# A change to a kernel

A Trainium2 kernel in Tile for eight cores. Each change is traced through the code before it is run; then its result is given, and at the end why.

## The inputs

From the reference program:

~~~python
D_MODEL = 1024
BATCH = 1
SEQ = 256
DEPTH = 2
HEAD_DIM = 128
MOBA_HEADS = 4
RET_HEADS = 4
MOBA_BLOCK = 256
MOBA_TOPK = 3
MOBA_QCHUNK = 32
RET_CHUNK = 128
CONV_WIDTH = 3
PEER_HEADS = 8
PEER_NKEYS = 128
PEER_NEXPERTS = PEER_NKEYS * PEER_NKEYS
PEER_TOPK = 16
PEER_DKEY = 256
PEER_TOKCHUNK = 128
ROPE_THETA = 10000.0
EPS = 1e-6
N_EVEN = (DEPTH + 1) // 2
N_ODD = DEPTH // 2
MOBA_W = MOBA_HEADS * HEAD_DIM
RET_W = RET_HEADS * HEAD_DIM
EVEN_SPLITS = (MOBA_W, MOBA_W, MOBA_W, RET_W, RET_W, RET_W, RET_W)
EVEN_IN = sum(EVEN_SPLITS)
EVEN_OUT_IN = MOBA_W + RET_W
kernel_name = "moba_retention_shortconv_peer_hybrid"
_drawn_inputs = setup_float32
def setup_float32(seed: int = 0) -> dict:
    key = jax.random.key(0)
    ks = jax.random.split(key, 16)
    f32 = jnp.float32
    nrm = lambda k, shape, sc: jax.random.normal(k, shape, f32) * sc
    return {
        "x": nrm(ks[0], (BATCH, SEQ, D_MODEL), 1.0),
        "norm_mix": 1.0 + nrm(ks[1], (DEPTH, D_MODEL), 0.02),
        "norm_ffn": 1.0 + nrm(ks[2], (DEPTH, D_MODEL), 0.02),
        "even_w_in": nrm(ks[3], (N_EVEN, D_MODEL, EVEN_IN), D_MODEL ** -0.5),
        "even_w_out": nrm(ks[4], (N_EVEN, EVEN_OUT_IN, D_MODEL), EVEN_OUT_IN ** -0.5),
        "odd_w_in": nrm(ks[5], (N_ODD, D_MODEL, 3 * D_MODEL), D_MODEL ** -0.5),
        "odd_conv": nrm(ks[6], (N_ODD, CONV_WIDTH, D_MODEL), CONV_WIDTH ** -0.5),
        "odd_w_out": nrm(ks[7], (N_ODD, D_MODEL, D_MODEL), D_MODEL ** -0.5),
        "peer_w_q": nrm(ks[8], (DEPTH, D_MODEL, PEER_HEADS * PEER_DKEY), D_MODEL ** -0.5),
        "peer_sub_keys": nrm(ks[9], (DEPTH, PEER_HEADS, 2, PEER_NKEYS, PEER_DKEY // 2), (PEER_DKEY // 2) ** -0.5),
        "peer_u": nrm(ks[10], (DEPTH, PEER_NEXPERTS, D_MODEL), D_MODEL ** -0.5),
        "peer_v": nrm(ks[11], (DEPTH, PEER_NEXPERTS, D_MODEL), 0.1),
        "final_norm": 1.0 + nrm(ks[12], (D_MODEL,), 0.02),
    }
def setup_float32(seed=0):
    import zlib
    import numpy as np
    out = dict(_drawn_inputs(seed))
    spreads = {}
    factors = {'norm_ffn': 5.115, 'final_norm': 2.886}
    for name, (base, spread) in spreads.items():
        noise = np.random.default_rng([zlib.crc32(name.encode()), seed]).standard_normal(out[name].shape)
        drawn = base * np.exp(spread * noise) if base else spread * noise
        out[name] = __import__('jax').numpy.asarray(drawn.astype(out[name].dtype))
    for name, factor in factors.items():
        out[name] = (out[name] * factor).astype(out[name].dtype)
    return out
def setup_inputs():
    return {k: jnp.asarray(v).astype(jnp.bfloat16) for k, v in setup_float32(0).items()}
~~~

## The kernel

This version passes the check below.

~~~python
import ml_dtypes
import numpy as np
import concourse.bass as bass
from concourse import mybir
F32 = mybir.dt.float32
BF = mybir.dt.bfloat16
U32 = mybir.dt.uint32
I32 = mybir.dt.int32
AF = mybir.ActivationFunctionType
OP = mybir.AluOpType
AX = mybir.AxisListType
RG = [list(range(8))]
CORES = ("core_a", "core_b", "hbm")
EPS = 1e-6
SCALE = 128 ** -0.5
def input_shard_spec():
    return {
        "even_w_out": (None, CORES, None),
        "odd_w_out": (None, CORES, None),
        "odd_conv": (None, None, CORES),
        "peer_w_q": (None, None, CORES),
        "peer_sub_keys": (None, CORES, None, None, None),
        "peer_u": (None, CORES, None),
        "peer_v": (None, CORES, None),
    }
def _tables():
    p = np.arange(128)
    t = np.arange(256)
    inv = 10000.0 ** (-np.arange(64, dtype=np.float32) / 64)
    ang = (t.astype(np.float32)[None, :] * inv[:, None].astype(np.float32)).astype(np.float64)
    cos, sin = np.cos(ang), np.sin(ang)
    rope = np.stack([np.concatenate([cos, cos], 0), np.concatenate([sin, -sin], 0)], 1)
    n = (np.arange(2)[None, :, None] * 128 + p[:, None, None])
    m = t[None, None, :]
    cmask = np.where(m <= n, 0.0, -1e30)
    dec = np.zeros((8, 128, 2, 256))
    flags = np.zeros((8, 128, 2))
    for c in range(8):
        if c < 4:
            flags[c, :, 0] = 1.0
        else:
            flags[c, :, 1] = 1.0
            g = 1.0 - 2.0 ** (-5.0 - (c - 4))
            dec[c] = np.where(m <= n, g ** np.maximum(n - m, 0) * SCALE, 0.0)
    percore = np.concatenate([dec.reshape(8, 128, 512), flags], 2)
    sel = (p[:, None, None] % 16 + 16 * np.arange(2)[None, :, None] == np.arange(32)[None, None, :])
    onesb = (p[:, None] % 32 == p[None, :] % 32) / 1024.0
    blk = (p[:, None, None] // 32 == np.arange(4)[None, :, None]) * np.ones((1, 1, 16))
    tsel = (p[:, None] % 32 == np.arange(32)[None, :])
    hm = (p[:, None, None] // 16 == np.arange(8)[None, :, None]) * np.ones((1, 1, 16))
    f = lambda a: np.ascontiguousarray(a.reshape(a.shape[0], -1), dtype=np.float32)
    cf = np.concatenate([f(rope), f(onesb)], 1)
    cb = np.concatenate(
        [f(np.eye(128)), f(sel), f(np.tile(t[None, :128], (128, 1))), f(blk), f(tsel), f(hm), f(cmask)], 1
    )
    return cf, cb.astype(ml_dtypes.bfloat16), percore.astype(np.float32)
def kernel(tc, ins, outs):
    nc = tc.nc
    out = outs[0]
    V, A, P, T = nc.vector, nc.scalar, nc.gpsimd, nc.tensor
    cf_np, cb_np, pc_np = _tables()
    cf_d = nc.inline_tensor(cf_np, name="cf")
    cb_d = nc.inline_tensor(cb_np, name="cb")
    pc_d = nc.inline_tensor(pc_np, name="pcc")
    pid = nc.partition_id()
    base = pid * 128 + (pid // 4) * 1024
    gbase = (pid % 4) * 128 + 3072
    with (
        tc.sbuf_pool(name="c", bufs=1) as cp,
        tc.sbuf_pool(name="tab", bufs=1) as tb,
        tc.sbuf_pool(name="w", bufs=1) as wp,
        tc.psum_pool(name="ps", bufs=2) as ps,
        tc.manual_schedule(engines={mybir.EngineType.SP}),
    ):
        def bank(tag, dt=F32):
            return ps.tile([128, 512 if dt == F32 else 1024], dt, name=tag, tag=tag)
        def sb(name, shape, dt=F32, tag=None, bufs=1):
            return wp.tile([128, *shape], dt, name=name, tag=tag or name, bufs=bufs)
        ld = nc.sync.dma_start
        idt = cp.tile([128, 128], BF, name="idt")
        ld(out=idt[:], in_=cb_d[:, 0:128])
        x_sb = sb("x_sb", [2, 1024], BF, tag="Gs", bufs=2)
        for a in range(2):
            ld(out=x_sb[:, a, :], in_=ins["x"][0][128 * a : 128 * a + 128, :])
        grow = wp.tile([35, 128], BF, name="grow", tag="grow")
        for j, src in enumerate((ins["norm_mix"][0], ins["norm_ffn"][0], ins["norm_mix"][1], ins["norm_ffn"][1])):
            nc.scalar.dma_start(out=grow[8 * j : 8 * j + 8, :], in_=src.rearrange("(k p) -> k p", p=128))
        nc.scalar.dma_start(out=grow[32:35, :], in_=ins["odd_conv"][0])
        win = cp.tile([128, 8, 4, 128], BF, name="win", tag="win")
        w0 = ins["even_w_in"][0]
        def wcols(off, n):
            return w0[:, bass.ds(off, n)].rearrange("(k p) c -> p k c", p=128)
        for s, o in ((0, 0), (1, 512), (2, 1024)):
            ld(out=win[:, :, s, :], in_=wcols(base + o, 128))
        cf = cp.tile([128, cf_np.shape[1]], F32, name="cf_sb")
        ld(out=cf[:], in_=cf_d[:, :])
        ld(out=win[:, :, 3, :], in_=wcols(gbase, 128))
        cb = cp.tile([128, cb_np.shape[1] - 128], BF, name="cb_sb")
        ld(out=cb[:], in_=cb_d[:, 128:])
        pcs = wp.tile([128, 514], F32, name="pcs", tag="iot8")
        ld(out=pcs[:], in_=pc_d[bass.ds(pid, 1)].rearrange("o p f -> (o p) f"))
        wo = [cp.tile([128, 1024], BF, name=nm) for nm in ("even_w_out", "odd_w_out")]
        xown = wp.tile([32, 1024], BF, name="xown", tag="part2")
        gfin = cp.tile([128, 256], BF, name="gfin")
        idb = idt[:]
        sel = cb[:, 0:64].rearrange("p (a t) -> p a t", a=2)
        iot = cb[:, 64:192]
        blk = cb[:, 192:256].rearrange("p (h a) -> p h a", h=4)
        tsel = cb[:, 256:288]
        hm = cb[:, 288:416].rearrange("p (h a) -> p h a", h=8)
        cmask = cb[:, 416:928].rearrange("p (a m) -> p a m", a=2)
        cosT = cf[:, 0:256]
        sinT = cf[:, 256:512]
        onesb = cf[:, 512:640]
        dec = pcs[:, 0:512].rearrange("p (a m) -> p a m", a=2)
        fm = pcs[:, 512:513]
        fr = pcs[:, 513:514]
        ones = cp.tile([128, 128], F32, name="ones")
        V.memset(ones[:], 1.0)
        onem = cp.tile([128, 128], BF, name="onem")
        V.memset(onem[:], 1.0 / 1024)
        gcol = cp.tile([128, 35], F32, name="gcol")
        gsf = gcol[:, 0:32].rearrange("p (j k) -> p j k", j=4)
        mhalf = cp.tile([128, 2], F32, name="mhalf")
        V.memset(mhalf[:], -0.5)
        tiny = cp.tile([128, 1], F32, name="tiny")
        idf = cp.tile([128, 128], F32, name="idf")
        uT = [[None] * 16, [None] * 16]
        vt = [[None] * 4, [None] * 4]
        un = [[None] * 8, [None] * 8]
        wqt = [None, None]
        chain = []
        def ldt(o, i, depth=3):
            ins_ = ld(out=o, in_=i).ins
            if len(chain) >= depth:
                tc.add_manual_dep(
                    ins_, chain[-depth].name, mybir.DependencyInfo(mybir.DependencyClass.Sync, mybir.DependencyReason.DATA),
                    reason="bounds the table loads an exchange queues behind",
                )
            chain.append(ins_)
        def load_u(l, c):
            src = ins["peer_u"][l].rearrange("(c i p) d -> c p i d", p=128, i=2)
            un[l][c] = tb.tile([128, 2, 1024], BF, name="un", tag="un", bufs=3)
            for i in range(2):
                ldt(un[l][c][:, i], src[c][:, i])
        def load_v(l, c):
            src = ins["peer_v"][l].rearrange("(c i p) d -> c p i d", p=128, i=4)
            vt[l][c] = tb.tile([128, 4, 1024], BF, name="v", tag="v", bufs=4)
            for i in range(4):
                ldt(vt[l][c][:, i], src[c][:, i])
        def load_wq(l):
            wqt[l] = tb.tile([128, 8, 256], BF, name=f"wq{l}")
            ldt(wqt[l][:], ins["peer_w_q"][l].rearrange("(k p) c -> p k c", p=128))
        def evac(o, i, on):
            if on is V:
                return V.tensor_copy(out=o, in_=i)
            return A.copy(out=o, in_=i)
        def after(first, done):
            if done is not None:
                tc.add_manual_dep(
                    first, done.name, mybir.DependencyInfo(mybir.DependencyClass.NoSync, mybir.DependencyReason.SCHED_ONLY),
                    reason="tables are prepared in the gaps of the main path",
                )
        def prep_u(l, i, done, on, edone=None):
            b_ = bank("tp", BF)
            for k in range(8):
                after(T.transpose(b_[:, 128 * k : 128 * k + 128], un[l][i // 2][:, i % 2, 128 * k : 128 * k + 128], idb).ins, done)
            uT[l][i] = tb.tile([128, 8, 128], BF, name="uT", tag="uT", bufs=24)
            after(evac(uT[l][i][:].rearrange("p a b -> p (a b)"), b_[:], on).ins, edone)
        upos = [0, 0]
        def prep_next(l, n, done=None, eng=(A,), edone=None):
            for e in range(n):
                if upos[l] < 16:
                    prep_u(l, upos[l], done, eng[e % len(eng)], edone)
                    upos[l] += 1
        kn = sb("kn", [4, 128], BF)
        ldt(kn[:], ins["peer_sub_keys"].rearrange("l h q n d -> n (l h q) d"))
        ld(out=wo[0][:], in_=ins["even_w_out"][0])
        ld(out=xown[:], in_=ins["x"][0][bass.ds(pid * 32, 32), :])
        for c in range(2):
            load_u(0, c)
        load_wq(0)
        for c in range(2, 8):
            load_u(0, c)
        for c in range(4):
            load_v(0, c)
        def warm(n, done=None):
            b_ = bank("h")
            for _ in range(n):
                after(T.matmul(b_[:], onem[:], onem[:].unsqueeze(1).to_broadcast([128, 4, 128]), start=True, stop=True).ins, done)
        def rsq(o, i, eng):
            eng.tensor_scalar(out=o, in0=i, scalar1=EPS, scalar2=None, op0=OP.add)
            P.tensor_tensor(out=o, in0=o, in1=mhalf[0 : o.shape[0], 0 : o.shape[-1]], op=OP.pow)
        with tc.manual_schedule(engines={mybir.EngineType.PE}):
            warm(8)
            gb = bank("tp", BF)
            T.transpose(gb[:, 0:35], grow[:], idb[0:35, 0:35])
            V.tensor_copy(out=gcol[:], in_=gb[:, 0:35])
            A.activation(out=tiny[:], in_=ones[:, 0:1], func=AF.Exp)
            ss = sb("ss", [2])
            junk = sb("junk", [256], BF, tag="hx0")
            xT0 = sb("xT0", [8, 256], BF, tag="xT")
            rs0 = sb("rs0", [2])
            for a in range(2):
                b_ = bank("tp", BF)
                for k in range(8):
                    T.transpose(b_[:, 128 * k : 128 * k + 128], x_sb[:, a, 128 * k : 128 * k + 128], idb)
                V.tensor_tensor(
                    out=xT0[:, :, 128 * a : 128 * a + 128], in0=b_[:].rearrange("p (k t) -> p k t", k=8),
                    in1=gsf[:, 0, :].unsqueeze(2).to_broadcast([128, 8, 128]), op=OP.mult,
                )
                jk = sb("jk", [1024], BF, tag="rec", bufs=2)
                A.activation(out=jk[:], in_=x_sb[:, a, :], func=AF.Square, scale=1.0 / 32, accum_out=ss[:, a : a + 1])
            rsq(rs0[:], ss[:], P)
            warm(3)
            rrow = bank("h")
            diag = sb("diag", [2, 128], tag="sg")
            csr = sb("csr", [2, 256], tag="O1", bufs=2)
            qk, qb2 = [], []
            for s in range(2):
                b_ = bank("r")
                qb2.append(b_)
                for a in range(2):
                    for k in range(8):
                        T.matmul(b_[:, 128 * a : 128 * a + 128], win[:, k, s, :], xT0[:, k, 128 * a : 128 * a + 128], start=k == 0, stop=k == 7)
                if s == 0:
                    for a in range(2):
                        V.tensor_scalar(out=diag[:, a, :], in0=idb, scalar1=rs0[:, a : a + 1], scalar2=None, op0=OP.mult)
                        T.matmul(rrow[:, 128 * a : 128 * a + 128], ones[:], diag[:, a, :], start=True, stop=True)
            vg = bank("g")
            vg3 = vg[:].rearrange("p (a c) -> p a c", a=2)
            v_sb = sb("v_sb", [2, 128], BF)
            gr = sb("gr", [2, 128], tag="O2", bufs=2)
            for a in range(2):
                for k in range(8):
                    mv = T.matmul(vg3[:, a, :], xT0[:, k, 128 * a : 128 * a + 128], win[:, k, 2:4, :].rearrange("p a b -> p (a b)"), start=k == 0, stop=k == 7)
        V.tensor_tensor(out=csr[:], in0=rrow[:, 0:256].unsqueeze(1).to_broadcast([128, 2, 256]), in1=cf[:, 0:512].rearrange("p (c t) -> p c t", c=2), op=OP.mult)
        for s in range(2):
            b_ = qb2[s]
            t1 = sb("t1", [256], tag="W", bufs=3)
            t2 = sb("t2", [256], tag="W", bufs=3)
            V.tensor_tensor(out=t1[:], in0=b_[:, 0:256], in1=csr[:, 0, :], op=OP.mult)
            for lo, hi in ((0, 64), (64, 0)):
                V.tensor_tensor(out=t2[lo : lo + 64, :], in0=b_[hi : hi + 64, 0:256], in1=csr[hi : hi + 64, 1, :], op=OP.mult)
            r_ = sb(f"qk{s}", [256], BF)
            V.tensor_tensor(out=r_[:], in0=t1[:], in1=t2[:], op=OP.add)
            qk.append(r_)
        for a in range(2):
            A.activation(out=v_sb[:, a, :], in_=vg3[:, a, 0:128], func=AF.Copy, scale=rs0[:, a : a + 1])
            A.activation(out=gr[:, a, :], in_=vg3[:, a, 128:256], func=AF.Copy, scale=rs0[:, a : a + 1])
        oT = sb("oT", [2, 8, 16], BF, tag="oT")
        st = [{}, {}]
        for a in range(2):
            M = 128 * (a + 1)
            st[a]["s"] = bank("r")
            T.matmul(st[a]["s"][:, 0:M], qk[0][:, 128 * a : 128 * a + 128], qk[1][:, 0:M], start=True, stop=True)
        kT = tb.tile([128, 4, 128], BF, name="kT")
        b_ = bank("tp", BF)
        for i in range(4):
            after(T.transpose(b_[:, 128 * i : 128 * i + 128], kn[:, i, :], idb).ins, mv.ins)
        A.copy(out=kT[:].rearrange("p a b -> p (a b)"), in_=b_[:, 0:512])
        for a in range(2):
            M = 128 * (a + 1)
            b_ = st[a]["s"]
            sm = sb("sm", [256], tag="W", bufs=3)
            V.tensor_tensor(out=sm[:, 0:M], in0=b_[:, 0:M], in1=cmask[:, a, 0:M], op=OP.add)
            nm = sb("nm", [1], bufs=2)
            V.tensor_reduce(out=nm[:], in_=sm[:, 0:M], axis=AX.X, op=OP.max)
            V.tensor_scalar(out=nm[:], in0=nm[:], scalar1=-SCALE, scalar2=None, op0=OP.mult)
            pe = sb("pe", [256], tag=("c", "hsq")[a])
            sum_ = sb("sum", [1], bufs=2)
            ex = A.activation(out=pe[:, 0:M], in_=sm[:, 0:M], func=AF.Exp, scale=SCALE, bias=nm[:], accum_out=sum_[:])
            st[a].update(pe=pe, sum=sum_)
        prep_next(0, 2, edone=ex.ins)
        sg = sb("sg_", [2, 128], tag="sg")
        A.activation(out=sg[:], in_=gr[:], func=AF.Tanh, scale=0.5)
        for a in range(2):
            M = 128 * (a + 1)
            p2 = sb("p2", [256], tag="W", bufs=3)
            V.tensor_tensor(out=p2[:, 0:M], in0=st[a]["s"][:, 0:M], in1=dec[:, a, 0:M], op=OP.mult)
            pb = sb("pb", [256], BF, tag="qhi", bufs=2)
            V.scalar_tensor_tensor(out=pb[:, 0:M], in0=st[a]["pe"][:, 0:M], scalar=fm, in1=p2[:, 0:M], op0=OP.mult, op1=OP.add)
            tpb = bank("tp", BF)
            for m in range(a + 1):
                T.transpose(tpb[:, 128 * m : 128 * m + 128], pb[:, 128 * m : 128 * m + 128], idb)
            pT = sb("pT", [256], BF, tag="qlo", bufs=2)
            V.tensor_copy(out=pT[:, 0:M], in_=tpb[:, 0:M])
            st[a]["pT"] = pT
        for a in range(2):
            rf = sb("rf", [1], bufs=2)
            V.reciprocal(out=rf[:], in_=st[a]["sum"][:])
            V.tensor_tensor(out=rf[:], in0=rf[:], in1=fm, op=OP.mult)
            st[a]["rf"] = rf
        V.scalar_tensor_tensor(out=sg[:], in0=sg[:], scalar=1.0, in1=gr[:], op0=OP.add, op1=OP.mult)
        for a in range(2):
            ob = bank("g")
            st[a]["o"] = ob
            for m in range(a + 1):
                T.matmul(ob[:, 0:128], st[a]["pT"][:, 128 * m : 128 * m + 128], v_sb[:, m, :], start=m == 0, stop=m == a)
            os_ = sb("os", [1], bufs=2)
            sq_ = A.activation(out=junk[:, 0:128], in_=ob[:, 0:128], func=AF.Square, scale=128**-0.5, accum_out=os_[:])
            rsq(os_[:], os_[:], P)
            st[a]["os"] = os_
        prep_next(0, 3, edone=sq_.ins)
        for a in range(2):
            os_ = st[a]["os"]
            V.tensor_scalar(out=os_[:], in0=os_[:], scalar1=fr, scalar2=0.5, op0=OP.mult, op1=OP.mult)
            ff = sb("ff", [128], tag="qb", bufs=2)
            V.tensor_scalar(out=ff[:], in0=sg[:, a, :], scalar1=os_[:], scalar2=st[a]["rf"][:], op0=OP.mult, op1=OP.add)
            og = sb("og", [128], BF, bufs=2)
            V.tensor_tensor(out=og[:], in0=st[a]["o"][:, 0:128], in1=ff[:], op=OP.mult)
            tpb = bank("tp", BF)
            T.transpose(tpb[:, 0:128], og[:], idb)
            V.tensor_copy(
                out=oT[:, :, 4 * a : 4 * a + 4, :].rearrange("p t s a -> p s t a"),
                in_=tpb[:, 0:128].rearrange("p (s t a) -> p s t a", s=4, t=2),
            )
        def exchange(*pairs, **kw):
            with tc.collective(replica_groups=RG, shared_outs=[d for d, _ in pairs], sems=len(pairs)) as cc:
                incs = [cc.remote_dma_broadcast_einops(d, s_, remote_sem=m, **kw) for (d, s_), m in zip(pairs, cc.sems)]
                for (d, _), m, n in zip(pairs, cc.sems, incs):
                    cc.wait_inc(m, n, acquire=[d])
        def scatter(*pairs):
            exchange(*pairs, rearrange="R (S a) x -> S (R a) x")
        def project_out(zT, w_):
            recs, parts, last = [], [], None
            for t in range(2):
                bb = [bank("r" if t == 0 else "g") for _ in range(2)]
                for d in range(2):
                    last = T.matmul(bb[d][:], zT[:, t].rearrange("p s a -> p (s a)"), w_[:, 512 * d : 512 * d + 512], start=True, stop=True)
                part = sb("part", [1024], BF, bufs=2)
                V.tensor_copy(out=part[:, 0:512], in_=bb[0][:])
                A.copy(out=part[:, 512:1024], in_=bb[1][:])
                recs.append(sb("rec", [1024], BF, bufs=2))
                parts.append(part)
            scatter(*[(r[:], p_[:]) for r, p_ in zip(recs, parts)])
            return recs, last.ins
        def add_T(recs, h_old):
            h = sb("hT", [8, 32], bufs=2)
            b_ = bank("tp")
            b3 = b_[:, 0:256].rearrange("p (k t) -> p k t", k=8)
            for t in range(2):
                for k in range(8):
                    T.matmul(b3[:, k, 16 * t : 16 * t + 16], recs[t][:, 128 * k : 128 * k + 128], sel[:, 0, 0:16], start=True, stop=True)
            V.tensor_tensor(out=h[:], in0=b3, in1=h_old, op=OP.add)
            return h
        def norm_T(h, j, lo):
            hg = sb("hg", [8, 32], tag="c")
            V.tensor_tensor(out=hg[:], in0=h[:], in1=gsf[:, j, :].unsqueeze(2).to_broadcast([128, 8, 32]), op=OP.mult)
            sq = sb("sq", [8, 32], BF, tag="hsq")
            A.activation(out=sq[:], in_=h[:], func=AF.Square)
            b_ = bank("tp")
            rv = b_[0:32, 0:1]
            for k in range(8):
                nd = T.matmul(rv, sq[:, k, :], onem[:, 0:1], start=k == 0, stop=k == 7)
            rc = sb("rc", [1])
            rsq(rc[0:32, :], rv, V)
            rd = sb("rd", [32])
            V.tensor_scalar(out=rd[0:32, :], in0=idt[0:32, 0:32], scalar1=rc[0:32, :], scalar2=None, op0=OP.mult)
            rw = b_[:, 32:64]
            nd = T.matmul(rw, ones[0:32, :], rd[0:32, :], start=True, stop=True)
            rwb = rw.unsqueeze(1).to_broadcast([128, 8, 32])
            xh = sb("xh", [8, 32], BF)
            V.tensor_tensor(out=xh[:], in0=hg[:], in1=rwb, op=OP.mult)
            xa = sb("xa", [8, 256], BF, tag="xT")
            f2 = lambda t: t[:].rearrange("p k t -> p (k t)")
            if not lo:
                exchange((xa[:], f2(xh)), repeat="R p f -> S p R f")
                return xa, None, nd.ins
            V.tensor_tensor(out=hg[:], in0=hg[:], in1=rwb, op=OP.mult)
            xl = sb("xl", [8, 32], BF)
            V.tensor_tensor(out=xl[:], in0=hg[:], in1=xh[:], op=OP.subtract)
            xal = sb("xal", [8, 256], BF)
            exchange((xa[:], f2(xh)), (xal[:], f2(xl)), repeat="R p f -> S p R f")
            return xa, xal, nd.ins
        def peer(l, xa_, xal):
            xa = xa_[:].rearrange("p r (k t a) -> p k t r a", k=8, t=2)
            hid = [sb("hid", [4, 2, 8, 16], BF, bufs=4) for _ in range(4)]
            hpos, pe_done, hbs, gelus = [0], [None], [], []
            def H(n):
                for _ in range(n):
                    i = hpos[0]
                    hpos[0] += 1
                    if i >= 16:
                        return
                    prep_next(l, max(0, i + 2 - upos[l]), pe_done[0])
                    if i % 2 == 0:
                        hbs.append(bank("r" if i // 2 in (2, 3) else "h"))
                    hb = hbs[-1]
                    for k in range(8):
                        m_ = T.matmul(hb[:, 256 * (i % 2) : 256 * (i % 2) + 256], uT[l][i][:, k, :], xa[:, k], start=k == 0, stop=k == 7)
                    pe_done[0] = m_.ins
                    if i % 2:
                        g_ = A.activation(
                            out=hid[i // 4][:, i % 4 - 1 : i % 4 + 1].rearrange("p i t r a -> p (i t r a)"),
                            in_=hb[:], func=AF.Gelu,
                        )
                        gelus.append(g_.ins)
            tvx = sb("tvx", [2, 2, 2, 16])
            ix = sb("ix", [2, 2, 16], U32)
            qb = {}
            for z_, src in enumerate((xa_, xal)):
                for p_ in (1, 0):
                    if z_ == 0:
                        qb[p_] = bank("r")
                    rhs = src[:].rearrange("p r (k t) -> p k r t", k=8)
                    for k in range(8):
                        T.matmul(qb[p_][:, 0:256], wqt[l][:, k, 128 * p_ : 128 * p_ + 128], rhs[:, k], start=z_ == 0 and k == 0, stop=z_ == 1 and k == 7)
            for p_ in (1, 0):
                q_ = qb[p_][:, 0:256].rearrange("p (r t a) -> p t r a", r=8, t=2)
                qh = sb("qh", [2, 8, 16], BF, tag="qhi", bufs=2)
                A.copy(out=qh[:], in_=q_)
                qlo = sb("qlo", [2, 8, 16], BF, tag="qlo", bufs=2)
                V.tensor_tensor(out=qlo[:], in0=q_, in1=qh[:], op=OP.subtract)
                scb = bank("g")
                for r in range(2):
                    for z_, qq in enumerate((qh, qlo)):
                        m_ = T.matmul(scb[:, 128 * r : 128 * r + 128], qq[:, r].rearrange("p r a -> p (r a)"), kT[:, 2 * l + p_, :], start=z_ == 0, stop=z_ == 1)
                pe_done[0] = m_.ins
                H(1)
                sc = sb("sc", [2, 128], tag="sc", bufs=2)
                A.copy(out=sc[:].rearrange("p a b -> p (a b)"), in_=scb[:, 0:256])
                for r in range(2):
                    s2 = sb("s2", [128], tag="s2", bufs=2)
                    tv = tvx[:, r, 0, p_]
                    V.max(out=tv[:, 0:8], in_=sc[:, r])
                    V.match_replace(out=s2[:], in_to_replace=tv[:, 0:8], in_values=sc[:, r], imm_value=-3e38)
                    V.max(out=tv[:, 8:16], in_=s2[:])
                    V.max_index(out=ix[:, r, p_, 0:8], in_max=tv[:, 0:8], in_values=sc[:, r])
                    V.max_index(out=ix[:, r, p_, 8:16], in_max=tv[:, 8:16], in_values=s2[:])
            top = sb("top", [2, 2, 1])
            V.tensor_copy(out=top[:], in_=tvx[:, :, 0, :, 0:1])
            V.tensor_tensor(out=tvx[:, :, 0], in0=tvx[:, :, 0], in1=top[:].to_broadcast([128, 2, 2, 16]), op=OP.subtract)
            V.tensor_copy(out=tvx[:, :, 1], in_=ix[:])
            ee = A.activation(out=tvx[:, :, 0], in_=tvx[:, :, 0], func=AF.Exp)
            e_done = ee.ins
            rcv = sb("rcv", [2, 2, 2, 16])
            scatter((rcv[:].rearrange("p t v q s -> p (t v q s)"), tvx[:].rearrange("p t v q s -> p (t v q s)")))
            et = rcv[:, :, 0]
            H(5)
            for g_ in gelus:
                after(g_, e_done)
            e_pos = len(gelus)
            H(1)
            ixf = sb("ixf", [2, 2, 16], BF)
            V.tensor_copy(out=ixf[:], in_=rcv[:, :, 1])
            LI = sb("LI", [2, 2, 128], BF)
            lay = bank("g")
            for r in range(2):
                V.tensor_tensor(
                    out=LI[:, r].rearrange("p v (h a) -> p v h a", h=8),
                    in0=ixf[:, r].unsqueeze(2).to_broadcast([128, 2, 8, 16]),
                    in1=hm.unsqueeze(1).to_broadcast([128, 2, 8, 16]), op=OP.mult,
                )
                for p_ in range(2):
                    o = 32 * p_ + 16 * r
                    T.matmul(lay[:, o : o + 16], LI[:, r, p_, :], sel[:, 0, 0:16], start=True, stop=True)
            las = sb("las", [2, 32], BF)
            A.copy(out=las[:].rearrange("p a b -> p (a b)"), in_=lay[:, 0:64])
            H(2)
            c_ = sb("c_", [2, 16, 16], tag="part2")
            for r in range(2):
                P.tensor_tensor(
                    out=c_[:, r], in0=et[:, r, 0, :].unsqueeze(2).to_broadcast([128, 16, 16]),
                    in1=et[:, r, 1, :].unsqueeze(1).to_broadcast([128, 16, 16]), op=OP.mult,
                )
            cd = sb("cd", [2, 54])
            o = 0
            for a0, na, nb in ((0, 1, 16), (1, 1, 8), (2, 2, 5), (4, 4, 3), (8, 8, 1)):
                V.tensor_tensor(
                    out=cd[:, :, o : o + na * nb].rearrange("p r (a b) -> p r a b", a=na),
                    in0=et[:, :, 0, a0 : a0 + na].unsqueeze(3).to_broadcast([128, 2, na, nb]),
                    in1=et[:, :, 1, 0:nb].unsqueeze(2).to_broadcast([128, 2, na, nb]), op=OP.mult,
                )
                o += na * nb
            tt = sb("tt", [2, 16])
            for r in range(2):
                V.max(out=tt[:, r, 0:8], in_=cd[:, r, :])
                V.match_replace(out=cd[:, r, :], in_to_replace=tt[:, r, 0:8], in_values=cd[:, r, :], imm_value=-1.0)
                V.max(out=tt[:, r, 8:16], in_=cd[:, r, :])
            z = sb("z", [2])
            V.tensor_reduce(out=z[:], in_=tt[:], axis=AX.X, op=OP.add)
            V.reciprocal(out=z[:], in_=z[:])
            tz = sb("tz", [2, 16], BF)
            cm = sb("cm", [2, 16, 16], BF)
            ct = sb("ct", [32, 16], BF)
            for r in range(2):
                V.scalar_tensor_tensor(out=cm[:, r], in0=c_[:, r], scalar=tt[:, r, 15:16], in1=c_[:, r], op0=OP.is_ge, op1=OP.mult)
                V.tensor_scalar(out=tz[:, r, :], in0=sel[:, 0, 0:16], scalar1=z[:, r : r + 1], scalar2=None, op0=OP.mult)
                L = sb("L", [16, 128], BF, tag="GT", bufs=2)
                V.tensor_tensor(
                    out=L[:].rearrange("p a (h b) -> p a h b", h=8),
                    in0=cm[:, r].unsqueeze(2).to_broadcast([128, 16, 8, 16]),
                    in1=hm.unsqueeze(1).to_broadcast([128, 16, 8, 16]), op=OP.mult,
                )
                if r == 0:
                    ctb = bank("r")
                for a in range(16):
                    o = 256 * r + 16 * a
                    T.matmul(ctb[:, o : o + 16], L[:, a, :], tz[:, r, :], start=True, stop=True)
                A.copy(out=ct[:, 16 * r : 16 * r + 16, :], in_=ctb[:, 256 * r : 256 * r + 256].rearrange("p (a t) -> p t a", a=16))
                H(1)
            gts = []
            for half in range(2):
                Gs = sb("Gs", [128, 16], BF, bufs=2)
                for g2 in range(2):
                    t0 = 16 * half + 8 * g2
                    O1 = sb("O1", [128, 8], BF, bufs=2)
                    O2 = sb("O2", [128, 8], BF, bufs=2)
                    Cb = sb("Cb", [8, 8, 16], BF, bufs=2)
                    for p_, o_ in ((1, O2), (0, O1)):
                        V.tensor_tensor(
                            out=o_[:], in0=iot8[:], in1=las[:, p_, t0 : t0 + 8].unsqueeze(1).to_broadcast([128, 128, 8]), op=OP.is_equal,
                        )
                    V.tensor_tensor(
                        out=Cb[:], in0=ct[:, t0 : t0 + 8, :].unsqueeze(2).to_broadcast([128, 8, 8, 16]),
                        in1=hm.unsqueeze(1).to_broadcast([128, 8, 8, 16]), op=OP.mult,
                    )
                    Ws = []
                    for g4 in range(2):
                        wb_ = bank("r")
                        for i in range(4):
                            T.matmul(wb_[:, 128 * i : 128 * i + 128], Cb[:, 4 * g4 + i].rearrange("p h a -> p (h a)"), O2[:, :, 4 * g4 + i], start=True, stop=True)
                        W = sb("W", [4, 128], BF, tag="W", bufs=3)
                        evac(W[:].rearrange("p a b -> p (a b)"), wb_[:], V if g4 == 0 else A)
                        Ws.append(W)
                    H(1)
                    for g4 in range(2):
                        gp = bank("g")
                        for i in range(4):
                            T.matmul(gp[:, 128 * i : 128 * i + 128], Ws[g4][:, i, :], O1[:, :, 4 * g4 + i], start=True, stop=True)
                        tl = 8 * g2 + 4 * g4
                        A.copy(out=Gs[:, :, tl : tl + 4].rearrange("p i t -> p t i"), in_=gp[:].rearrange("p (t i) -> p t i", t=4))
                    H(1)
                GT = sb("GT", [8, 16, 16], BF, bufs=2)
                exchange((GT[:].rearrange("p r i t -> p r (i t)"), Gs[:].rearrange("p (s i) t -> p s (i t)", s=8)), rearrange="R p S x -> S p R x")
                gts.append(GT)
            H(16)
            A.activation(out=tiny[:], in_=hid[3][:, 3, 1, 7, 15:16], func=AF.Exp)
            recs = []
            for t in range(2):
                for c in range(4):
                    V.tensor_tensor(
                        out=hid[c][:, :, t], in0=hid[c][:, :, t],
                        in1=gts[t][:, :, 4 * c : 4 * c + 4, :].rearrange("p r i a -> p i r a"), op=OP.mult,
                    )
                part = sb("part", [1024], BF, bufs=2)
                rec = sb("rec", [1024], BF, bufs=2)
                for d in range(2):
                    b_ = bank("r" if t == 0 else "g")
                    for i in range(16):
                        last = T.matmul(b_[:], hid[i // 4][:, i % 4, t].rearrange("p r a -> p (r a)"), vt[l][i // 4][:, i % 4, 512 * d : 512 * d + 512], start=i == 0, stop=i == 15)
                    o = 512 * d
                    V.tensor_copy(out=part[:, o : o + 256], in_=b_[:, 0:256])
                    A.copy(out=part[:, o + 256 : o + 512], in_=b_[:, 256:512])
                    scatter((rec[:, o : o + 512], part[:, o : o + 512]))
                recs.append(rec)
            return recs, last.ins
        recs, done = project_out(oT, wo[0])
        win1 = cp.tile([128, 8, 3, 128], BF, name="win1", tag="win")
        w1 = ins["odd_w_in"][0].rearrange("(k p) c -> p k c", p=128)
        for s in range(3):
            ldt(win1[:, :, s, :], w1[:, :, bass.ds(pid * 128 + 1024 * s, 128)])
        ldt(wo[1][:], ins["odd_w_out"][0])
        for q in range(4):
            ldt(gfin[32 * q : 32 * q + 32, :], ins["final_norm"][256 * q : 256 * q + 256].partition_broadcast(32))
        load_wq(1)
        for c in range(8):
            load_u(1, c)
        for c in range(4):
            load_v(1, c)
        hx0 = sb("hx0", [8, 32], BF)
        b_ = bank("tp", BF)
        for k in range(8):
            T.transpose(b_[:, 32 * k : 32 * k + 32], xown[:, 128 * k : 128 * k + 128], idb[0:32, 0:32])
        V.tensor_copy(out=hx0[:].rearrange("p k t -> p (k t)"), in_=b_[:, 0:256])
        V.tensor_copy(out=idf[:], in_=idb)
        iot8 = sb("iot8", [128, 8], BF)
        V.tensor_copy(out=iot8[:], in_=iot.unsqueeze(2).to_broadcast([128, 128, 8]))
        prep_next(0, 4, done, (A, V))
        h = add_T(recs, hx0[:])
        xa, xal, nd = norm_T(h, 1, True)
        prep_next(0, 7, nd, (A, V))
        with tc.manual_schedule(engines={mybir.EngineType.PE}):
            recs, done = peer(0, xa, xal)
        prep_next(1, 3, done, (A, V))
        h = add_T(recs, h[:])
        xa, _, nd = norm_T(h, 2, False)
        prep_next(1, 4, nd)
        cwf = gcol[:, 32:35]
        b1 = bank("r")
        b2 = bank("g")
        xn1 = xa[:].rearrange("p r (k t) -> p k r t", k=8)
        for s in (1, 2, 0):
            o = b1[:, 256 * s : 256 * s + 256] if s < 2 else b2[:, 0:256]
            for k in range(8):
                done = T.matmul(o, win1[:, k, s, :], xn1[:, k], start=k == 0, stop=k == 7)
        prep_next(1, 3, done.ins)
        cg = sb("cg", [256], tag="W", bufs=3)
        A.copy(out=cg[:], in_=b1[:, 256:512])
        uu = sb("uu", [258], tag="W", bufs=3)
        V.memset(uu[:, 0:2], 0.0)
        V.tensor_tensor(out=uu[:, 2:258], in0=b2[:, 0:256], in1=cg[:], op=OP.mult)
        y = sb("y", [256], tag="W", bufs=3)
        V.tensor_scalar(out=y[:], in0=uu[:, 0:256], scalar1=cwf[:, 0:1], scalar2=None, op0=OP.mult)
        V.scalar_tensor_tensor(out=y[:], in0=uu[:, 1:257], scalar=cwf[:, 1:2], in1=y[:], op0=OP.mult, op1=OP.add)
        V.scalar_tensor_tensor(out=y[:], in0=uu[:, 2:258], scalar=cwf[:, 2:3], in1=y[:], op0=OP.mult, op1=OP.add)
        zT = sb("zT", [2, 8, 16], BF, tag="oT")
        for t in range(2):
            V.tensor_tensor(
                out=zT[:, t], in0=b1[:, 0:256].rearrange("p (s t a) -> p t s a", s=8, t=2)[:, t],
                in1=y[:].rearrange("p (s t a) -> p t s a", s=8, t=2)[:, t], op=OP.mult,
            )
        recs, done = project_out(zT, wo[1])
        prep_next(1, 2, done, (A, V))
        h = add_T(recs, h[:])
        xa, xal, nd = norm_T(h, 3, True)
        prep_next(1, 4, nd)
        with tc.manual_schedule(engines={mybir.EngineType.PE}):
            recs, done = peer(1, xa, xal)
        hnb = bank("tp")
        for k in range(8):
            T.matmul(hnb[32 * (k // 2) : 32 * (k // 2) + 32, 128 * (k % 2) : 128 * (k % 2) + 128], h[:, k, :], idf[:], start=True, stop=True)
        hn = sb("hn", [256], tag="W", bufs=3)
        V.tensor_copy(out=hn[:], in_=hnb[:, 0:256])
        b_ = bank("tp")
        for q in range(4):
            for t in range(2):
                T.matmul(b_[32 * q : 32 * q + 32, 0:256], sel[:, t, :], recs[t][:, 256 * q : 256 * q + 256], start=t == 0, stop=t == 1)
        V.tensor_tensor(out=hn[:], in0=b_[:, 0:256], in1=hn[:], op=OP.add)
        s_ = sb("hs", [1])
        junk = sb("junk", [256], BF, tag="hx0")
        A.activation(out=junk[:, 0:256], in_=hn[:], func=AF.Square, accum_out=s_[:])
        b2 = bank("tp")
        T.matmul(b2[:, 0:1], onesb, s_[:], start=True, stop=True)
        rsq(s_[:], b2[:, 0:1], V)
        fin = sb("fin", [256], BF, tag="hx0")
        V.scalar_tensor_tensor(out=fin[:], in0=hn[:], scalar=s_[:], in1=gfin[:], op0=OP.mult, op1=OP.mult)
        fa = sb("fa", [8, 256], BF, tag="xT")
        exchange((fa[:], fin[:]), repeat="R p f -> S p R f")
        o4 = out[0].rearrange("(r t) (q f) -> q t r f", r=8, q=4)
        for q in range(4):
            (nc.sync if q % 2 else nc.scalar).dma_start(out=o4[q], in_=fa[32 * q : 32 * q + 32, :, :])
~~~

## The check

Each version is built for the chip and then run in the instruction-level simulator with its race detector on. The run must end, and the outputs must be finite and agree with the reference within bounds. A version can fail by a data race, a semaphore race, a deadlock, NaN or inf, wrong values, a read of memory that it has not written, or a refusal by the build. The simulator fills memory that was never written with NaN and refuses most reads of bytes that still belong to an earlier tile. Tile gives a tile its slot at its first write; tiles of one tag take their slots in the order in which the code first writes them, while other ready work may be reordered; a deadlock over slots is found when the kernel is built. The race detector takes semaphore waits and drains, with what follows from them, as order. Queue order serves between TensorE's matmuls and transposes, except in the row-tile case below; on another engine it does not order a compute instruction's write after an earlier compute instruction's read, whatever the distance. It also counts as data races, when nothing orders them, two engines on one PSUM bank and 32-partition quadrant, reads included; two matmuls from different row tiles of one tiling mode into one bank and quadrant; and two Pool instructions in which different Q7 cores both read or both write the same 16 partitions, the cores being counted from each operand's start partition. A wait on an engine's compute instruction covers its earlier compute instructions. Most reads of SBUF or PSUM bytes last written under another tensor's name are refused, padding included.

## Change 1, to the kernel above

~~~diff
--- before.py
+++ after.py
@@ -124,6 +124,7 @@
         mhalf = cp.tile([128, 2], F32, name="mhalf")
         V.memset(mhalf[:], -0.5)
         tiny = cp.tile([128, 1], F32, name="tiny")
+        tick = cp.tile([128, 1], F32, name="tick")
         idf = cp.tile([128, 128], F32, name="idf")
         uT = [[None] * 16, [None] * 16]
         vt = [[None] * 4, [None] * 4]
@@ -140,7 +141,7 @@
             chain.append(ins_)
         def load_u(l, c):
             src = ins["peer_u"][l].rearrange("(c i p) d -> c p i d", p=128, i=2)
-            un[l][c] = tb.tile([128, 2, 1024], BF, name="un", tag="un", bufs=3)
+            un[l][c] = tb.tile([128, 2, 1024], BF, name="un", tag="un", bufs=4)
             for i in range(2):
                 ldt(un[l][c][:, i], src[c][:, i])
         def load_v(l, c):
@@ -161,17 +162,18 @@
                     first, done.name, mybir.DependencyInfo(mybir.DependencyClass.NoSync, mybir.DependencyReason.SCHED_ONLY),
                     reason="tables are prepared in the gaps of the main path",
                 )
-        def prep_u(l, i, done, on, edone=None):
-            b_ = bank("tp", BF)
+        def prep_u(l, i, done, on, edone=None, tag="h"):
+            b_ = bank(tag, BF)
             for k in range(8):
                 after(T.transpose(b_[:, 128 * k : 128 * k + 128], un[l][i // 2][:, i % 2, 128 * k : 128 * k + 128], idb).ins, done)
             uT[l][i] = tb.tile([128, 8, 128], BF, name="uT", tag="uT", bufs=24)
             after(evac(uT[l][i][:].rearrange("p a b -> p (a b)"), b_[:], on).ins, edone)
         upos = [0, 0]
-        def prep_next(l, n, done=None, eng=(A,), edone=None):
+        def prep_next(l, n, done=None, eng=(A,), edone=None, tag="h"):
             for e in range(n):
                 if upos[l] < 16:
-                    prep_u(l, upos[l], done, eng[e % len(eng)], edone)
+                    on = eng[e % len(eng)]
+                    prep_u(l, upos[l], done, on, edone[on] if isinstance(edone, dict) else edone, tag)
                     upos[l] += 1
         kn = sb("kn", [4, 128], BF)
         ldt(kn[:], ins["peer_sub_keys"].rearrange("l h q n d -> n (l h q) d"))
@@ -318,7 +320,9 @@
         def exchange(*pairs, **kw):
             with tc.collective(replica_groups=RG, shared_outs=[d for d, _ in pairs], sems=len(pairs)) as cc:
                 incs = [cc.remote_dma_broadcast_einops(d, s_, remote_sem=m, **kw) for (d, s_), m in zip(pairs, cc.sems)]
-                for (d, _), m, n in zip(pairs, cc.sems, incs):
+                for e, ((d, _), m, n) in enumerate(zip(pairs, cc.sems, incs)):
+                    if e:
+                        P.memset(tick[:], 0.0)
                     cc.wait_inc(m, n, acquire=[d])
         def scatter(*pairs):
             exchange(*pairs, rearrange="R (S a) x -> S (R a) x")
@@ -335,20 +339,22 @@
                 parts.append(part)
             scatter(*[(r[:], p_[:]) for r, p_ in zip(recs, parts)])
             return recs, last.ins
-        def add_T(recs, h_old):
+        def add_T(recs, h_old, l):
             h = sb("hT", [8, 32], bufs=2)
             b_ = bank("tp")
             b3 = b_[:, 0:256].rearrange("p (k t) -> p k t", k=8)
             for t in range(2):
                 for k in range(8):
-                    T.matmul(b3[:, k, 16 * t : 16 * t + 16], recs[t][:, 128 * k : 128 * k + 128], sel[:, 0, 0:16], start=True, stop=True)
+                    last = T.matmul(b3[:, k, 16 * t : 16 * t + 16], recs[t][:, 128 * k : 128 * k + 128], sel[:, 0, 0:16], start=True, stop=True)
             V.tensor_tensor(out=h[:], in0=b3, in1=h_old, op=OP.add)
-            return h
-        def norm_T(h, j, lo):
+            return h, last.ins
+        def norm_T(h_, j, lo, l):
+            h, added = h_
             hg = sb("hg", [8, 32], tag="c")
             V.tensor_tensor(out=hg[:], in0=h[:], in1=gsf[:, j, :].unsqueeze(2).to_broadcast([128, 8, 32]), op=OP.mult)
             sq = sb("sq", [8, 32], BF, tag="hsq")
-            A.activation(out=sq[:], in_=h[:], func=AF.Square)
+            sq_ = A.activation(out=sq[:], in_=h[:], func=AF.Square)
+            prep_next(l, 2, added, edone=sq_.ins)
             b_ = bank("tp")
             rv = b_[0:32, 0:1]
             for k in range(8):
@@ -361,18 +367,18 @@
             nd = T.matmul(rw, ones[0:32, :], rd[0:32, :], start=True, stop=True)
             rwb = rw.unsqueeze(1).to_broadcast([128, 8, 32])
             xh = sb("xh", [8, 32], BF)
-            V.tensor_tensor(out=xh[:], in0=hg[:], in1=rwb, op=OP.mult)
+            xh_ = V.tensor_tensor(out=xh[:], in0=hg[:], in1=rwb, op=OP.mult)
             xa = sb("xa", [8, 256], BF, tag="xT")
             f2 = lambda t: t[:].rearrange("p k t -> p (k t)")
             if not lo:
                 exchange((xa[:], f2(xh)), repeat="R p f -> S p R f")
-                return xa, None, nd.ins
+                return xa, None, nd.ins, xh_.ins
             V.tensor_tensor(out=hg[:], in0=hg[:], in1=rwb, op=OP.mult)
             xl = sb("xl", [8, 32], BF)
-            V.tensor_tensor(out=xl[:], in0=hg[:], in1=xh[:], op=OP.subtract)
+            xl_ = V.tensor_tensor(out=xl[:], in0=hg[:], in1=xh[:], op=OP.subtract)
             xal = sb("xal", [8, 256], BF)
             exchange((xa[:], f2(xh)), (xal[:], f2(xl)), repeat="R p f -> S p R f")
-            return xa, xal, nd.ins
+            return xa, xal, nd.ins, xl_.ins
         def peer(l, xa_, xal):
             xa = xa_[:].rearrange("p r (k t a) -> p k t r a", k=8, t=2)
             hid = [sb("hid", [4, 2, 8, 16], BF, bufs=4) for _ in range(4)]
@@ -383,7 +389,7 @@
                     hpos[0] += 1
                     if i >= 16:
                         return
-                    prep_next(l, max(0, i + 2 - upos[l]), pe_done[0])
+                    prep_next(l, max(0, i + 2 - upos[l]), pe_done[0], tag="tp")
                     if i % 2 == 0:
                         hbs.append(bank("r" if i // 2 in (2, 3) else "h"))
                     hb = hbs[-1]
@@ -509,7 +515,7 @@
                     O2 = sb("O2", [128, 8], BF, bufs=2)
                     Cb = sb("Cb", [8, 8, 16], BF, bufs=2)
                     for p_, o_ in ((1, O2), (0, O1)):
-                        V.tensor_tensor(
+                        (P if p_ == 0 and t0 else V).tensor_tensor(
                             out=o_[:], in0=iot8[:], in1=las[:, p_, t0 : t0 + 8].unsqueeze(1).to_broadcast([128, 128, 8]), op=OP.is_equal,
                         )
                     V.tensor_tensor(
@@ -522,7 +528,7 @@
                         for i in range(4):
                             T.matmul(wb_[:, 128 * i : 128 * i + 128], Cb[:, 4 * g4 + i].rearrange("p h a -> p (h a)"), O2[:, :, 4 * g4 + i], start=True, stop=True)
                         W = sb("W", [4, 128], BF, tag="W", bufs=3)
-                        evac(W[:].rearrange("p a b -> p (a b)"), wb_[:], V if g4 == 0 else A)
+                        evac(W[:].rearrange("p a b -> p (a b)"), wb_[:], V if t0 % 16 == 8 and g4 else A)
                         Ws.append(W)
                     H(1)
                     for g4 in range(2):
@@ -578,15 +584,15 @@
         iot8 = sb("iot8", [128, 8], BF)
         V.tensor_copy(out=iot8[:], in_=iot.unsqueeze(2).to_broadcast([128, 128, 8]))
         prep_next(0, 4, done, (A, V))
-        h = add_T(recs, hx0[:])
-        xa, xal, nd = norm_T(h, 1, True)
-        prep_next(0, 7, nd, (A, V))
+        h, added = add_T(recs, hx0[:], 0)
+        xa, xal, nd, xd = norm_T((h, added), 1, True, 0)
+        prep_next(0, 3, nd, (A, V), {A: None, V: xd})
         with tc.manual_schedule(engines={mybir.EngineType.PE}):
             recs, done = peer(0, xa, xal)
         prep_next(1, 3, done, (A, V))
-        h = add_T(recs, h[:])
-        xa, _, nd = norm_T(h, 2, False)
-        prep_next(1, 4, nd)
+        h, added = add_T(recs, h[:], 1)
+        xa, _, nd, xd = norm_T((h, added), 2, False, 1)
+        prep_next(1, 3, nd, (A, V), {A: None, V: xd})
         cwf = gcol[:, 32:35]
         b1 = bank("r")
         b2 = bank("g")
@@ -613,9 +619,9 @@
             )
         recs, done = project_out(zT, wo[1])
         prep_next(1, 2, done, (A, V))
-        h = add_T(recs, h[:])
-        xa, xal, nd = norm_T(h, 3, True)
-        prep_next(1, 4, nd)
+        h, added = add_T(recs, h[:], 1)
+        xa, xal, nd, xd = norm_T((h, added), 3, True, 1)
+        prep_next(1, 3, nd, (A, V), {A: None, V: xd})
         with tc.manual_schedule(engines={mybir.EngineType.PE}):
             recs, done = peer(1, xa, xal)
         hnb = bank("tp")
~~~

### Trace

1. The hunks, in order.
 - `tick`: new [128,1] F32 tile in `cp`.
 - `un`: `bufs` 3 to 4, 4096 B more per partition.
 - `prep_u`/`prep_next`: PSUM tag now defaults to "h" instead of "tp"; `edone` may be a dict keyed by engine.
 - `exchange`: a Pool memset of `tick` before every `wait_inc` but the first.
 - `add_T`/`norm_T`: extra return values; two table preparations inside `norm_T`.
 - `H`: preparations keep tag "tp".
 - `O1`: built on Pool when `t0` is nonzero. `W`: evacuated by ScalarE except one in four.
 - Call sites: new unpackings and preparation counts.

2. Space. In bytes per partition, `cp` holds idt 256, win 8192, cf 2560, cb 1856, wo 4096, gfin 512, ones 512, onem 256, gcol 140, mhalf, tiny and tick 16, idf 512: 18908. `tb` holds un 4×4096, v 4×8192, wq 2×4096, uT 24×2048, kT 1024: 107520. In `wp` the large tags are Gs 8192, GT 8192, hid 8192, and xT, xal, rec, part, O1, O2, Cb at 4096 each, W 3096. With pcs 2056, xown, hT and sc at 2048 and the small tags the sum is 82528. The total is 208956. The Trainium skill's SBUF page gives about 208 KiB usable. About 3,900 B remain; padding of some forty small tiles to 32 B takes well under 1 KiB. It fits, as far as printed allocations show.

3. PSUM space. Tags tp, h, r, g at two slots are eight banks, unchanged. A BF tile [128,1024] is 2048 B, the same as F32 [128,512], so "h" may hold both. All eight transposes fill the 1024 columns before the evacuation reads them, so no stale byte is read.

4. Can "h" slots form a cycle at the start? First writes run: warm(8) slot 0, warm(3) slot 1, `rrow` slot 0, first table slot 1, second slot 0. The second waits for `csr`, the reader of `rrow`. `csr` needs only the diag matmuls and cf. The evacuations go after `ex`, which needs scores on "r" banks. The next three tables wait for those evacuations and go after `sq_`, which needs `ob` on "g" banks. None of these main-path instructions needs an "h" bank later than `rrow`, so every wait points backward.

5. Layer 0 counts. 2+3+4 gives tiles 0–8; `norm_T` adds 9 and 10; `prep_next(0, 3, ...)` adds 11–13. `upos` is 14 on entering `peer`. At i=0 the need is max(0, 2−14)=0; at i=12 it is 0; at i=13 it is 1 and tile 14 is made; at i=14 tile 15; at i=15 the need is 17−16=1, but `upos[l] < 16` stops it. Each `uT[l][i]` therefore exists before its matmul, and tile 14 is made one trip ahead. These use "tp", which no open tile in `peer` holds, and the evacuation on ScalarE carries no `edone`.

6. Does the "h" rotation block `peer`? `hbs[0]` comes after the three tables 11–13 in tag order. Their transposes go after `nd`, and need `un[0][5]` and `un[0][6]`. Evacuations: A, V, A; the V one after `xd`, which precedes the exchange. None depends on anything inside `peer`, so `hbs[0]` gets its slot. Later "h" tiles release after their Gelu. `after(g_, e_done)` delays Gelus past the Exp; is there a chain? By then H(1) has opened `hbs[0]`, and p_=0 supplies i=1 with the same bank. The next H(5) reaches i=6 and follows the scatter; Exp depends on score banks "g" and on no later "h" bank. Closed.

7. Load queue with four `un` slots. `un[0][4..7]` reuse slots 0–3 after tiles 0–7, all made before the first `norm_T`. `un[1][3]` reuses the slot of `un[0][7]`, whose readers, tiles 14 and 15, now lie within `peer(0)`. SP stalls there. What lies behind it: the rest of `un[1]` and `v[1]`. `v[0]`, `win1`, `wo[1]`, `gfin` and `wq1` are ahead, so `peer(0)` needs nothing behind the stall.

8. Layer 1: 3 after `peer(0)`, 2 in `norm_T`, 3, 3, 2, 2 make 15; the last call makes one more. `uT` has 24 slots: tiles 8–15 reuse layer 0's first eight, read by finished H matmuls. `un[1][4..7]` follow layer 1 tiles 0–7. No forward wait appears.

9. `norm_T` placement. Transposes go after `added`, the last matmul of `add_T`; evacuations go after `sq_`, which reads `h`, itself from those matmuls. The following `rv` matmuls need `sq`, not the tables. NoSync edges stay on one engine each: A after `sq_`, V after `xd`/`xl_`, transposes after PE instructions. `edone[on]` finds A and V because `eng=(A, V)` and the dict holds both keys.

10. Names: `add_T` returns `(h, last.ins)`, all three sites unpack it; `norm_T` unpacks `h_` and returns four values on both paths, matched by four targets. `h` at `hnb` is still the tile.

11. `tick`. Exchanges have at most two pairs, so at most one memset each. It writes 128 partitions from partition 0 every time, so each Q7 core rewrites its own 16; the cross-core hazard on the GPSIMD page of the Trainium skill does not arise. Nothing reads `tick`. Each semaphore `m` still has its own `wait_inc(m, n, acquire=[d])`. Sends all precede the waits, so peers are not held up. How the collective block treats an ordinary Pool instruction is not printed.

12. Pool `O1`. Operands `iot8`, `las`, `O1` are SBUF BF tiles, no PSUM, starting at partition 0; the kernel already runs `P.tensor_tensor` with broadcast inputs for `c_`. Compare with is_equal gives 0 or 1, exact in BF; indices up to 127 are exact. Writers: `iot8` by V, `las` by A, both tracked. For t0=16 the slot comes from t0=0, whose readers are the `gp` matmuls; Pool sits behind or ahead of the half-0 exchange, which waits only for sends all cores can make. No cycle.

13. `W`: of t0=0, 8, 16, 24, V takes g4=1 at 8 and 24; A takes the rest. The reads are of "r" banks after their matmuls, under tracked dependencies. Three slots as before.

14. Weighing: no fault follows from the printed lines. The riskiest new access is the memset of `tick` amid collective waits, closed by `tick` having no reader and by the tracked dependencies between its writes; next are the moved "h" banks, closed by every evacuation depending only on earlier work, and the space margin of about 4 KiB. A pass is forecast.

Verdict before the run: it passes the check (chance of passing: 80 in 100).

### Result

The version was refused by the build.

~~~text
AssertionError: tensor_tensor on nc.gpsimd: is_equal with in0 dt.bfloat16, in1 dt.bfloat16 and out dt.bfloat16 has no Pool-engine datapath: with a floating-point out the Pool engine runs only pow, or add, subtract and mult on floating-point inputs (neuron-cc: NCC_IBIR766 "the Pool engine only supports pow/add/subtract/mult for float TensorTensor", or NCC_IXCG966 / NCC_IXCG083 when in0 is a 32- or 64-bit integer); use nc.vector.tensor_tensor
~~~

## Trying a fix

The message says that `nc.gpsimd` has no datapath for `tensor_tensor` with `is_equal` when in0, in1 and out are all bfloat16; with a floating-point out it names only pow, add, subtract and mult. The line is `(P if p_ == 0 and t0 else V).tensor_tensor(`, set by the change. At `half` 0, `g2` 0, `t0` is 0 and VectorE builds both tiles. At `g2` 1, `t0` is 8, and the pass with `p_` 0 sends `O1` to `P`; `iot8`, `las` and `O1` are all BF. The comparison must run on an engine that has it, and VectorE already runs it for `O2`. The other Pool `tensor_tensor` calls, `pow` in `rsq` and `mult` for `c_`, are allowed, so only this line returns to `V`.

~~~diff
--- before.py
+++ after.py
@@ -516,5 +516,5 @@
                     Cb = sb("Cb", [8, 8, 16], BF, bufs=2)
                     for p_, o_ in ((1, O2), (0, O1)):
-                        (P if p_ == 0 and t0 else V).tensor_tensor(
+                        V.tensor_tensor(
                             out=o_[:], in0=iot8[:], in1=las[:, p_, t0 : t0 + 8].unsqueeze(1).to_broadcast([128, 128, 8]), op=OP.is_equal,
                         )
~~~

No comparison is left on Pool, and `O1` is built as in the passing kernel, so this refusal goes. No tile or byte is added: the total stays near 208956 B of about 208 KiB. The refusal came before later parts were shown sound, so it may hide a fault in the `tick` memset inside the collective, the moved `h` banks or the space. Those waits all point backward and the writes of `tick` are under tracked dependencies, so a pass is likelier. Chance of passing: 77 in 100.

The patched version passed the check.

The run confirms that returning the comparison to VectorE removes the refusal, and that the other hunks, taken together, pass the check; none of them was tested alone, and the patched version was not run on a chip. The patch cures the fault and adds no order beyond the passing kernel's. It gives up the Pool build of `O1`, and with it any overlap of that compare with VectorE's work.

## Why change 1 failed

What Pool may run depends on the operation together with the dtypes, and a floating-point compare lies outside the set that the message gives. The rule comes from the build's own legality test. Before the change every `is_equal` ran on VectorE, and Pool's `tensor_tensor` calls were arithmetic ones. The change would have sent three of the four `O1` builds per `peer` call, six over both calls, to Pool.

On a chip. The build refuses this version, so no program exists and nothing reaches a chip.

The trace in hindsight. Step 12 visited the right line and closed it wrongly. It leaned on "the kernel already runs `P.tensor_tensor` with broadcast inputs for `c_`", but that call has `op=OP.mult`, and the other Pool `tensor_tensor`, in `rsq`, has `op=OP.pow`. Neither shows that a compare is legal. Exactness of 0 and 1 in BF was checked; whether Pool has the operation for these dtypes was assumed. With no precedent for `is_equal` on that engine in the kernel, the right close before the run was an open legality question.

Step 14 then left the Pool compare off its list of risks. The patched version's pass bears out its forecast for the risks that it did list, taken together: the `tick` memset, the moved "h" banks and the space.

To carry over. When an elementwise call is moved to the Pool engine, check its operation together with its input and output dtypes against what that engine runs. A Pool call of the same method with another operation, such as mult or pow, is no evidence for a compare.
